# A change to a kernel

A Trainium2 kernel in raw Bass. Each change is traced through the code before it is run; then its result is given, and at the end why.

## The inputs

From the reference program:

~~~python
D_MODEL = 1024
BATCH = 1
SEQ = 512
DEPTH = 1
D_POOL = D_MODEL // 2
POOL_WINDOWS = (2, 4, 8, 16)
N_POOL_GROUPS = len(POOL_WINDOWS)
POOL_GROUP_DIM = D_POOL // N_POOL_GROUPS
V_HEAD_DIM = 64
N_HEADS = (D_MODEL // 2) // V_HEAD_DIM
D_ATTN = N_HEADS * V_HEAD_DIM
D_MIX = D_POOL + D_ATTN
QK_NOPE_DIM = 64
QK_ROPE_DIM = 32
QK_DIM = QK_NOPE_DIM + QK_ROPE_DIM
Q_LORA_RANK = D_MODEL // 4
KV_LORA_RANK = D_MODEL // 8
ROPE_THETA = 10000.0
Q_BLOCK = 128
D_IN_PROJ = D_POOL + Q_LORA_RANK + KV_LORA_RANK + QK_ROPE_DIM
N_EXPERTS = 32
TOP_K = 4
D_EXPERT = D_MODEL
SWIGLU_ALPHA = 1.702
SWIGLU_LIMIT = 7.0
MOE_BLOCK = 128
RMS_EPS = 1e-6
H_A = 4
DK_A = 128
DV_A = 128
W_A = H_A * DV_A
CONV_W = 4
CHUNK = 64
H_B = 4
R_KV = 128
DV_B = 128
W_B = H_B * DV_B
H_IDX = 8
D_IDX = 64
TOPK_MAX = 256
N_BUCKETS = 32
MAX_EXACT = 16
MAX_DIST = 128
EPS = 1e-6
SPLITS = (3 * W_A, W_A, H_A, H_A, H_B * R_KV, R_KV, W_B, H_IDX * D_IDX, D_IDX, H_IDX)
D_IN = 3792
def setup_inputs(seed=0):
    out = dict(first_inputs(seed))
    for name, value in second_inputs(seed + 1).items():
        if name != "x":
            out[name + "_2"] = value
    return out
def setup_inputs(seed=0):
    import zlib
    import numpy as np
    out = dict(_drawn_inputs(seed))
    spreads = {}
    factors = {'b_gate_up': 8.0,
     'b_down': 8.0,
     'b_ada_2': 4.433,
     'g_gdn_2': 14.35,
     'g_kv_2': 8.0,
     'rel_bias_2': 2.917,
     'g_post_2': 3.882}
    for name, (base, spread) in spreads.items():
        noise = np.random.default_rng([zlib.crc32(name.encode()), seed]).standard_normal(out[name].shape)
        drawn = base * np.exp(spread * noise) if base else spread * noise
        out[name] = __import__('jax').numpy.asarray(drawn.astype(out[name].dtype))
    for name, factor in factors.items():
        out[name] = (out[name] * factor).astype(out[name].dtype)
    return out
~~~

## The kernel

This version passes the check below. Parts that the changes do not touch are left out, as marked.

~~~python
import math
from contextlib import ExitStack
import numpy as np
import concourse.bass as bass
from concourse import mybir
P = 128
F32, BF16, F16 = mybir.dt.float32, mybir.dt.bfloat16, mybir.dt.float16
F32R = mybir.dt.float32r
I32, U32 = mybir.dt.int32, mybir.dt.uint32
ALU = mybir.AluOpType
ACT = mybir.ActivationFunctionType
AX = mybir.AxisListType.X
S, D = 512, 1024
T, KT = S // P, D // P
# ... lines 15 to 19 left out
QLAT, KVLAT = 256, 128
D_IN1 = D_POOL + QLAT + KVLAT + ROPE
E, TOPK, DE = 32, 4, 1024
ALPHA, LIMIT = 1.702, 7.0
# ... lines 24 to 30 stand in the diff
HA, HB, HI, DI = 4, 4, 8, 64
D_IN2 = 3792
CONV = 4
KEEP = 128
BUCKETS = 32
GROUPS2 = (3208, 0, 512, 1024, 2056, 1536, 2696)
VEC = {}
# ... lines 38 to 52 left out
def constants():
    c = np.zeros((P, NCON), np.float32)
    p = np.arange(P)
    part, free = p[:, None], p[None, :]
    def put(name, value, n):
        c[:, CON[name]:CON[name] + n] = value
    put("ident", part == free, P)
    put("ones", 1.0, P)
    put("upper", part <= free, P)
# ... lines 62 to 73 left out
    levels = np.zeros((P, 9 * P), np.float32)
# ... lines 75 to 88 left out
class Place:
    def __init__(self, base, at, end):
        self.base, self.at, self.end = base, at, end
    def align(self):
        self.at += -self.at % 8
        return self.at
    def take(self, *shape, dt=F32, parts=P):
        n = int(np.prod(shape))
        words = n if dt not in (BF16, F16) else (n + 1) // 2
        assert self.at + words <= self.end, (self.at, words, self.end)
        ap = self.base[0:parts, self.at:self.at + words]
        self.at += words
        if dt != F32:
            ap = ap.bitcast(dt)
        if len(shape) == 2:
            ap = ap.rearrange("p (a b) -> p a b", a=shape[0])
        if len(shape) == 3:
            ap = ap.rearrange("p (a b c) -> p a b c", a=shape[0], b=shape[1])
        return ap
RING = CHUNKS * 2048
REST = 28632
PARTS_AT = REST - 2 * (PARTS - EARLY) * 2048
def build(nc, a, out):
    with ExitStack() as ctx:
        sems, stages = {}, []
        def sig(name):
            if name not in sems:
                sems[name] = nc.alloc_semaphore(f"{name}_{len(stages)}")
            return sems[name]
# ... lines 118 to 122 left out
        ring = ctx.enter_context(nc.sbuf_tensor("ring", [P, RING], F32))
        rest = ctx.enter_context(nc.sbuf_tensor("rest", [P, REST], F32))
        base = {"ring": nc.sbuf_base - 4 * (RING + REST), "rest": nc.sbuf_base - 4 * REST}
        def rounded(name, where, at, n):
# ... lines 127 to 133 left out
        bank = [ctx.enter_context(nc.psum_tensor(f"bank{n}", [P, 512], F32)) for n in range(8)]
        keep = Place(rest, 0, REST)
# ... lines 136 to 160 left out
        m["bias_dram"] = nc.dram_tensor("bias_by_distance", [HB, S + P], F32, kind="Internal").ap()
# ... lines 162 to 170 left out
def col(m, name, n=0, parts=P):
    at = VEC[name] + n
# ... lines 173 to 184 left out
def first_block(nc, a, m):
    sig, bank, ring, rest, x = m["sig"], m["bank"], m["ring"], m["rest"], m["x"]
    keep = Place(rest, m["first_free"], REST)
# ... lines 188 to 192 left out
    hT = head.take(KT, S)
# ... lines 194 to 253 left out
    SCALE = QK ** -0.5
# ... lines 255 to 263 left out
    with nc.Block() as block:
        @block.sync
        def _(sp):
# ... lines 267 to 269 left out
            rows = [("g_attn", a["g_attn_norm"].rearrange("l (r q) -> (l r) q", q=P)),
# ... lines 271 to 287 left out
            for k in range(2):
                src = a["w_q_b"][0, k * P:(k + 1) * P, :].rearrange("p (h c) -> p h c", h=H1)
                sp.dma_start(w_q[:, k, :].rearrange("p (h c) -> p h c", h=H1), src[:, :, 0:NOPE]).then_inc(sig("w_q_loaded"), 16)
                sp.dma_start(w_qr[:, k, :].rearrange("p (h c) -> p h c", h=H1), src[:, :, NOPE:QK]).then_inc(sig("w_q_loaded"), 16)
            src = a["w_kv_b"][0].rearrange("p (h c) -> p h c", h=H1)
# ... lines 293 to 323 left out
        def _(pool):
# ... lines 325 to 330 left out
            for k in range(2):
                src = w_qr[:, k, :].rearrange("p (h c) -> p h c", h=H1)
                dst = w_swap[:, k, :].rearrange("p (h c) -> p h c", h=H1)
# ... lines 334 to 371 left out
        def _(act):
# ... lines 373 to 424 left out
            for i in range(N_ATT):
# ... lines 426 to 428 left out
                nc.scalar.activation(probs[:, i % 2, 0:keys(i)], bank[i % 2][:, 0:keys(i)], ACT.Exp,
                                     bias=rowmax[:, i:i + 1], scale=SCALE,
# ... lines 431 to 486 left out
        def _(pe):
# ... lines 488 to 682 left out
        def _(dve):
# ... lines 684 to 867 left out
            V.tensor_copy(f["index"], bank[0][:, 0:1]).then_inc(sig("first_index"), 1)
# ... lines 869 to 897 left out
def load_chunk(sp, a, m, e, c, slot):
    dst = m["ring"][0:P, slot * 2048:(slot + 1) * 2048]
    if c < 8:
        src = a["w_gate_up"][0, e].rearrange("(k p) n -> p k n", p=P)[:, c, :]
    else:
        src = a["w_down"][0, e].rearrange("(k p q) n -> p k (q n)", p=P, q=2)[:, c - 8, :]
    sp.dma_start(dst, src).then_inc(m["sig"](f"chunk_loaded{c}"), 16)
def load_extra_chunk(sp, a, m, e, c):
    dst = m["ring"][0:P, c * 2048:(c + 1) * 2048]
    if c < 8:
        half, k = c // 4, 2 * (c % 4)
        w = a["w_gate_up"][0, e].rearrange("(k p) (g n) -> p k g n", p=P, g=2)
        dst = dst.rearrange("p (k g n) -> p k g n", k=2, g=2)
        for q in range(2):
            sp.dma_start(dst[:, q], w[:, k + q, :, half * 512:(half + 1) * 512]).then_inc(m["sig"](f"X_chunk_loaded{c}"), 16)
    else:
        k = 2 * (c - 8)
        w = a["w_down"][0, e].rearrange("(k p) n -> p k n", p=P)
        dst = dst.rearrange("p (k n) -> p k n", k=2)
# ... lines 917 to 935 left out
        ins = V.tensor_tensor(by_choice[:, t], by_choice[:, t], repeat(work[:, t, :], TOPK), ALU.mult)
# ... lines 937 to 959 left out
def expert_places(m, keep):
    f = {}
    def pair(name):
        at = keep.align()
        f[name] = keep.take(KT, P)
        f[name + "_second"] = keep.take(KT, P)
        for n, part in enumerate(("_hi", "_lo")):
# ... lines 967 to 976 left out
    keep.at = m["late_end"]
# ... lines 978 to 995 left out
def experts(nc, a, m):
    sig, bank, ring = m["sig"], m["bank"], m["ring"]
# ... lines 998 to 1007 left out
    def part(i, c):
        return c - 4 if isinstance(i, int) and i == 0 and c >= PARTS else c % PARTS
    def wait_lo(eng, i, c):
        eng.wait_ge(sig("lo_ready"), CHUNKS * i + c + 1)
# ... lines 1012 to 1015 left out
    with nc.Block() as block:
        @block.sync
        def _(sp):
            sp.dma_start(m["b_down"], a["b_down"][0]).then_inc(sig("b_down_loaded"), 16)
            sp.sem_inc(sig("y_stored"), 16)
            def store_rows(e):
                sp.wait_ge(sig("y_ready"), e + 3)
                sp.dma_start(m["y_dram"][bass.ts(e, P), :], y).then_inc(sig("y_stored"), 16)
# ... lines 1024 to 1043 left out
                wait_lo(sp, E - 1, c)
                load_chunk(sp, a, m, E - 1, c, c % RAW)
            wait_used(sp, E - 1, 7)
            sp.dma_start(f["g_final"], a["g_final"].rearrange("(o n) -> o n", o=1).partition_broadcast(P)).then_inc(sig("g_final_loaded"), 16)
# ... lines 1048 to 1056 stand in the diff
        @block.gpsimd
        def _(pool):
            chain = Chain(pool, sig("B_pool_own"))
# ... lines 1060 to 1076 left out
            for n in range(T * TOPK):
                if n >= 8:
                    if n - 8 in BY_TENSOR:
                        pool.wait_ge(sig("last_summed"), 2 * ((n - 8) // TOPK) + 2)
                    else:
                        pool.wait_ge(sig("combined"), BY_VECTOR.index(n - 8) + 1)
                pool.indirect_dma_start(out=m["results"][n % 8], out_offset=None, in_=m["y_dram"],
                                        in_offset=bass.IndirectOffsetOnAxis(ap=m["dest"][:, n // TOPK, n % TOPK:n % TOPK + 1].bitcast(U32), axis=0)).then_inc(sig(f"result_loaded{n}"), 16)
# ... lines 1085 to 1091 left out
        def _(act):
            act.sem_inc(sig("y_ready"), 2)
            act.sem_inc(sig("hi_ready"), EARLY)
            def make_hi(i, c, loads, free=None, counts=1):
                act.wait_ge(sig(f"chunk_loaded{c}"), 16 * loads)
                if free is not None:
                    wait_used(act, *free)
                nc.scalar.activation(hi[part(i, c)], raw(c), ACT.Copy).then_inc(sig("hi_ready"), counts)
# ... lines 1100 to 1111 left out
            def copy_y(i):
# ... lines 1113 to 1115 left out
                nc.scalar.activation(y[:, 512:D], bank[7][:], ACT.Copy).then_inc(sig("y_ready"), 1)
# ... lines 1117 to 1185 left out
        def _(pe):
# ... lines 1187 to 1202 left out
            def gate_up(i, c, counts=1):
                wait_lo(pe, i, c)
                w_hi, w_lo = hi[part(i, c)], lo[part(i, c)]
# ... lines 1206 to 1209 left out
            def down(i, c, counts=1):
                wait_lo(pe, i, c)
                w_hi, w_lo = (w[c % PARTS].rearrange("p (k n) -> p k n", k=2) for w in (hi, lo))
# ... lines 1213 to 1243 left out
            def expert_bias(n):
                if n == 0:
                    pe.wait_ge(sig("b_down_loaded"), 16)
                    for h in range(2):
                        pe.wait_ge(sig(f"clipped{h}"), E)
                if n == 3:
                    pe.wait_ge(sig("last_hotT"), 1)
                if n == 6:
                    pe.wait_ge(sig("y_ready"), E + 2)
                if n == 4:
                    for h in range(2):
                        pe.wait_ge(sig(f"actT_lo{h}"), E)
                nc.tensor.matmul(bank[SUM_BANKS[n]][:], m["gateT"][:, n // 2, :], m["b_down"][:, (n % 2) * 512:(n % 2 + 1) * 512], start=True, stop=False, skip_group_check=True)
# ... lines 1257 to 1279 left out
            expert_bias(0)
            expert_bias(1)
# ... lines 1282 to 1291 left out
                    pe.wait_ge(sig(f"actT_lo{(c - 8) // 2}"), E)
                down(E, c)
            def last_rows(n):
# ... lines 1295 to 1318 stand in the diff
            pe_turned(nc, pe, m, "", 3)
            extra_pe(nc, pe, m, n_extra)
        @block.vector
        def _(dve):
# ... lines 1323 to 1327 left out
            def make_lo(i, c, counts=1):
                dve.wait_ge(sig("hi_ready"), CHUNKS * i + c + 1)
                V.tensor_tensor(lo[part(i, c)], raw(c), hi[part(i, c)].bitcast(F32), ALU.subtract).then_inc(sig("lo_ready"), counts)
            def list_of(e):
                for t in range(T):
                    ins = V.tensor_scalar(hot[:, t, :], iota, m["slot"][:, t, bass.ds(e, 1)], None, ALU.is_equal)
                ins.then_inc(sig("hot_ready"), 1)
            def index(n):
                dve.wait_ge(sig("index_done"), n - 1)
                V.tensor_copy(f["index"], bank[6][:, 0:1]).then_inc(sig("index_ready"), 1)
            def activate(i, before_last=None):
# ... lines 1339 to 1345 left out
                if before_last is not None:
# ... lines 1347 to 1350 left out
            def rows_lo(n):
                for h in range(2):
                    dve.wait_ge(sig(f"xT_hi{h}"), n)
                    V.tensor_tensor(flat(xT_lo, h), bank[5 - h][:], flat(xT_hi, h).bitcast(F32), ALU.subtract).then_inc(sig(f"xT_lo{h}"), 1)
            def act_lo(h, n):
                dve.wait_ge(sig(f"actT_hi{h}"), n)
                V.tensor_tensor(flat(actT_lo, h), bank[4 + h][:], flat(actT_hi, h).bitcast(F32), ALU.subtract).then_inc(sig(f"actT_lo{h}"), 1)
# ... lines 1358 to 1417 left out
            def add_row(n):
                t, at = n // TOPK, BY_VECTOR.index(n)
# ... lines 1420 to 1422 left out
                V.scalar_tensor_tensor(out=x[:, t, :], in0=m["results"][n % 8], scalar=m["gates"][:, t, n % TOPK:n % TOPK + 1], in1=x[:, t, :], op0=ALU.mult, op1=ALU.add).then_inc(sig("combined"), 1)
            def add_sums(t):
                dve.wait_ge(sig("combined"), len([n for n in BY_VECTOR if n // TOPK <= t]))
                for c in range(2):
# ... lines 1427 to 1429 left out
                    V.tensor_tensor(o, bank[SUM_BANKS[n]][:], o, ALU.add).then_inc(sig("x_summed"), 1)
# ... lines 1431 to 1453 left out
def act_squares(nc, act, m, pre, t):
    sig, A, xn, c = m["sig"], nc.scalar, m["f"]["xn"], slice(t, t + 1)
    act.wait_ge(sig(pre + "x_summed"), 2 * t + 2)
    A.activation(xn[t], m["x"][:, t, :], ACT.Square, accum_out=m["square_x"][:, c]).then_inc(sig(pre + "squares"), 1)
    act.wait_ge(sig(pre + "squares"), 2 * t + 1)
    act.wait_ge(sig(pre + "xg_ready"), t + 1)
    A.activation(xn[t], m["xg"][:, t, :], ACT.Square, accum_out=m["square_xg"][:, c]).then_inc(sig(pre + "squares"), 1)
def dve_scale_at(nc, dve, m, chain, pre, t):
    sig, V, c = m["sig"], nc.vector, slice(t, t + 1)
    dve.wait_ge(sig(pre + "squares"), 2 * t + 2)
    chain.link(V.scalar_tensor_tensor(out=m["scale_at"][:, c], in0=m["square_x"][:, c], scalar=EPS, in1=m["square_xg"][:, c], op0=ALU.mult, op1=ALU.add))
    V.tensor_scalar(m["scale_at"][:, c], m["scale_at"][:, c], 1.0 / D, EPS * EPS, ALU.mult, ALU.add).then_inc(sig(pre + "scale_at"), 1)
def pool_root(nc, pool, m, pre, t):
    sig, c = m["sig"], slice(t, t + 1)
    pool.wait_ge(sig(pre + "scale_at"), t + 1)
    nc.gpsimd.tensor_tensor(m["scale_xn"][:, c], m["scale_at"][:, c], m["half"], ALU.pow).then_inc(sig(pre + "scale_xn"), 1)
def pool_scale_x(nc, pool, m, chain, pre):
    pool.wait_ge(m["sig"](pre + "scale_at"), T)
    chain.link(nc.gpsimd.tensor_scalar(m["var_x"], m["square_x"], 1.0 / D, EPS, ALU.mult, ALU.add))
    return nc.gpsimd.tensor_tensor(m["scale_x"], m["var_x"], m["half"].broadcast_to([P, T]), ALU.pow)
def act_scaled(nc, act, m, pre, t):
    sig = m["sig"]
# ... lines 1476 to 1479 left out
    sig = m["sig"]
    dve.wait_ge(sig(pre + "scale_xn"), t + 1)
    nc.vector.tensor_scalar(m["f"]["xn"][t], m["xg"][:, t, :], m["scale_xn"][:, t:t + 1], None, ALU.mult).then_inc(sig(pre + "xn_by_vector"), 1)
def pe_turned(nc, pe, m, pre, t):
    sig, xn = m["sig"], m["f"]["xn"]
    if t < T - 1:
        pe.wait_ge(sig(pre + "xn_ready"), t + 1)
    else:
        pe.wait_ge(sig(pre + "xn_by_vector"), 1)
    for h in range(2):
        for k in range(4 * h, 4 * h + 4):
            ins = nc.tensor.transpose(m["bank"][SUM_BANKS[2 * t + h]][:, (k % 4) * P:(k % 4 + 1) * P], xn[t][:, k * P:(k + 1) * P], con(m, "ident", P))
        ins.then_inc(sig(pre + "hT_turned"), 1)
def act_turned(nc, act, m, pre, t):
    act.wait_ge(m["sig"](pre + "hT_turned"), 2 * t + 1)
    for k in range(4):
        ins = nc.scalar.activation(m["hT"][:, k, t * P:(t + 1) * P], m["bank"][SUM_BANKS[2 * t]][:, k * P:(k + 1) * P], ACT.Identity, bias=m["mod_shift"][:, k:k + 1], scale=m["mod_scale"][:, k:k + 1])
    return ins
def dve_turned(nc, dve, m, pre, t):
    dve.wait_ge(m["sig"](pre + "hT_turned"), 2 * t + 2)
    for k in range(4, KT):
        o = slice((k - 4) * P, (k - 3) * P)
# ... lines 1502 to 1509 stand in the diff
def extra_expert(eng, m, j):
    return eng.value_load(m["extra_i"][0:1, bass.ds(j, 1)], min_val=0, max_val=E - 1)
def wait_all_else(eng, m):
    sig = m["sig"]
# ... lines 1514 to 1517 left out
    for n in range(T * TOPK):
        eng.wait_ge(sig(f"result_loaded{n}"), 16)
def extra_sync(nc, sp, a, m, n):
# ... lines 1521 to 1527 stand in the diff
            e = extra_expert(sp, m, j)
# ... lines 1529 to 1537 stand in the diff
        wait_all_else(pool, m)
        with pool.Fori(0, n) as j:
            pool.wait_ge(sig("X_index_ready"), j + 1)
            pool.sem_inc(sig("X_gather_begins"), 1)
# ... lines 1542 to 1545 left out
def extra_act(nc, act, m, n):
    sig, bank, f = m["sig"], m["bank"], m["f"]
    xT, gate, sigm, actT, y, hot_gateT = (f[name] for name in ("xT", "gate", "sigm", "actT", "y", "hot_gateT"))
    act.sem_inc(sig("X_y_ready"), 1)
    with act.If(n > 0):
        wait_all_else(act, m)
        with act.Fori(0, n) as j:
# ... lines 1553 to 1564 left out
            nc.scalar.activation(y[:, 512:D], bank[7][:], ACT.Copy).then_inc(sig("X_y_ready"), 1)
            act.wait_ge(sig("X_hot_turned"), j + 1)
            nc.scalar.activation(hot_gateT.rearrange("p t n -> p (t n)"), bank[4][:], ACT.Copy).then_inc(sig("X_hotT_ready"), 1)
# ... lines 1568 to 1574 left out
def extra_pe(nc, pe, m, n):
    sig, bank, ring, f, ident = m["sig"], m["bank"], m["ring"], m["f"], con(m, "ident", P)
    hot, xg, xT, act_, actT, y, hot_gate, hot_gateT = (f[name] for name in ("hot", "xg", "xT", "act", "actT", "y", "hot_gate", "hot_gateT"))
# ... lines 1578 to 1634 left out
def extra_dve(nc, dve, m, n):
    sig, bank, f, iota, x = m["sig"], m["bank"], m["f"], con(m, "iota", P), m["x"]
# ... lines 1637 to 1639 left out
    with dve.If(n > 0):
        wait_all_else(dve, m)
        with dve.Fori(0, n) as j:
# ... lines 1643 to 1647 left out
            V.tensor_copy(f["index"], bank[6][:, 0:1]).then_inc(sig("X_index_ready"), 1)
# ... lines 1649 to 1659 left out
            for t in range(T):
                ins = V.tensor_scalar(hot_gate[:, t, :], hot[:, t, :], f["total"][:, t, bass.ds(e, 1)], None, ALU.mult)
# ... lines 1662 to 1678 left out
        for t in range(T):
            dve_turned(nc, dve, m, "X_", t)
def second_block(nc, a, m, out):
# ... lines 1682 to 1689 stand in the diff
    v_new = [u_sb[:, 0], LT[:, 1], LT[:, 3], LT[:, 1]]
    mid = Place(ring, 3 * 4096, 4 * 4096)
    hT = m["hT"]
    inverse, inverseT = mid.take(T, HA, P), mid.take(T, HA, P)
    mid = Place(ring, 3 * 4096, 4 * 4096)
# ... lines 1695 to 1714 stand in the diff
    taps = keep.take(2, S + 4)
    square = keep.take(2, S)
    var, inv, tmp = keep.take(S), keep.take(S), keep.take(S)
    bias = keep.take(HB, S)
# ... lines 1719 to 1721 left out
    beta, g, gc, eg, egl, gl, bg, s1, s2, s3 = (keep.take(T, 4) for _ in range(10))
    a_log, dt_bias = keep.take(4), keep.take(4)
    w_index = keep.take(T, HI)
    ss, ssv, ssi, sst, ss2 = (keep.take(T) for _ in range(5))
    best = keep.take(8)
    half = keep.take(1)
# ... lines 1728 to 1736 stand in the diff
    SCALE_B = P ** -0.5
    N_B = T * HB
# ... lines 1739 to 1744 stand in the diff
        @block.sync
        def _(sp):
            sp.dma_start(w_small[:, :, 0:72], a["w_in_2"][0, :, 3720:3792].rearrange("(k p) n -> p k n", p=P)).then_inc(sig("w_small_loaded"), 16)
            sp.dma_start(w_small[:, :, 72:80], a["w_in_2"][0, :, 2048:2056].rearrange("(k p) n -> p k n", p=P)).then_inc(sig("w_small_loaded"), 16)
            sp.dma_start(w_small[:, :, 80:208], a["w_in_2"][0, :, 2568:2696].rearrange("(k p) n -> p k n", p=P)).then_inc(sig("w_small_loaded"), 16)
# ... lines 1750 to 1773 stand in the diff
            for k in (2, 3, 4, 5, 6, 7, 0, 1):
                if k == 0:
                    sp.wait_ge(sig("inverseT_step"), 7 * T)
# ... lines 1777 to 1782 left out
        def _(pool):
            chain = Chain(pool, sig("D_pool_own"))
            pool.wait_ge(sig("half_ready"), 1)
            def root_of(v, y):
                return nc.gpsimd.tensor_tensor(y, v, half.broadcast_to([P, v.shape[1]]), ALU.pow)
            pool.wait_ge(sig("var_ready"), 1)
# ... lines 1789 to 1796 stand in the diff
                    pool.wait_ge(sig("chunks_ready"), t + 1)
                    pool.wait_ge(sig("qg_ready"), T)
                if 2 <= i < T + 2:
# ... lines 1800 to 1803 left out
                nc.gpsimd.tensor_tensor(step_L[:, i % 2], LT[:, t], repeat(levels[:, n, :], HA), ALU.mult).then_inc(sig("step_ready"), 1)
            def sum_bias(j):
                t, h = j // HB, j % HB
# ... lines 1807 to 1809 left out
                else:
                    pool.wait_ge(sig("bias_turned"), HB)
                    pool.wait_ge(sig("chosen"), 3)
                mask = negmask if t == 0 else score[t]
                nc.gpsimd.tensor_tensor(bias_sum[:, j % 2, 0:n], bias[:, h, 3 * P - t * P:3 * P - t * P + n], mask, ALU.add).then_inc(sig("bias_sum_ready"), 1)
            pool.wait_ge(sig("levels_loaded"), 16)
# ... lines 1816 to 1826 left out
            for t in range(T):
                pool.wait_ge(sig("o_var_ready"), t + 1)
                nc.gpsimd.tensor_tensor(o_scale[:, t, :], o_var[:, t, :], half.broadcast_to([P, HA]), ALU.pow).then_inc(sig("o_root"), 1)
# ... lines 1830 to 1833 left out
        def _(act):
            chain = Chain(act, sig("D_scalar_own"))
            A = nc.scalar
# ... lines 1837 to 1846 stand in the diff
                        act.wait_ge(sig("bias_row_done"), 1)
                        A.activation(bias_row[:, 0:S], bank[7][0:HB, :], ACT.Copy)
                        A.activation(bias_row[:, S:S + P], bank[6][0:HB, 0:P], ACT.Copy).then_inc(sig("bias_row_ready"), 1)
# ... lines 1850 to 1855 stand in the diff
            A.sem_inc(sig("small_ready"), 1)
            for t in range(T):
                src = bank[6 + t // 3][:, (t % 3) * 144 + 16:(t % 3) * 144 + 144]
                ins = A.activation(square[:, 0, t * P:(t + 1) * P], src, ACT.Square, accum_out=ss[:, t:t + 1])
            chain.link(ins)
            A.sem_inc(sig("ckv_squares"), 1)
            for i in range(3 * HI):
                t = 1 + i // HI
                n = (t + 1) * P
                if i == 10:
                    act.wait_ge(sig("ckv_turned"), 1)
                    A.activation(ckvT, bank[4][:], ACT.Copy).then_inc(sig("ckvT_ready"), 1)
# ... lines 1868 to 1870 left out
                A.activation(relu[:, i % 2, 0:n], bank[2 + i % 2][:, 0:n], ACT.Relu).then_inc(sig("relu_ready"), 1)
            act.wait_ge(sig("ab_ready"), 1)
            A.activation(beta, small[:, :, 8:12], ACT.Exp, scale=-1.0).then_inc(sig("b_exp"), 1)
            act.wait_ge(sig("decay_loaded"), 32)
            A.activation(a_log, a_log, ACT.Exp).then_inc(sig("a_exp"), 1)
            A.activation(s2, s2, ACT.Exp, scale=-1.0).then_inc(sig("ab_exp"), 1)
            act.wait_ge(sig("taps_zero"), 1)
            def tail_of(n):
                act.wait_ge(sig("conv_ready"), n + 1)
                act.wait_ge(sig("relu_read"), 3 * HI)
                A.activation(relu[:, n % 2, :], qkvT[:, n, :], ACT.Sigmoid).then_inc(sig("conv_sigm"), 1)
                if n < 8:
# ... lines 1883 to 1885 left out
                    A.activation(square[:, n % 2, :], qkvT[:, n, :], ACT.Square).then_inc(sig("qk_squared"), 1)
            for n in range(12):
                act.wait_ge(sig("tile_done"), 6 + n)
# ... lines 1889 to 1900 stand in the diff
                        act.wait_ge(sig("z_ready"), j - 1)
                    act.wait_ge(sig("tile_read"), i + 1)
                    act.wait_ge(sig("qk_summed"), 8)
                    A.activation(square[:, j % 2, :], dst, ACT.Sigmoid).then_inc(sig("z_sigm"), 1)
            for h in range(HB):
                act.wait_ge(sig("bias_done"), h + 1)
                A.activation(bias[:, h, :], bank[4 + h % 2][:], ACT.Copy).then_inc(sig("bias_turned"), 1)
            for t in range(T):
# ... lines 1909 to 1911 left out
                A.activation(decay_row[:, t % 2], bank[0 + 4 * (t % 2)][:].rearrange("p (h n) -> p h n", h=HA), ACT.Exp).then_inc(sig("decay_row_ready"), 1)
                A.activation(diff[:, t % 2], diff[:, t % 2], ACT.Exp).then_inc(sig("decay_ready"), 1)
                A.activation(egl[:, t, :], egl[:, t, :], ACT.Exp).then_inc(sig("egl_ready"), 1)
                if t == 0:
                    act.wait_ge(sig("gc_ready"), 1)
                    A.activation(eg, gc, ACT.Exp).then_inc(sig("eg_ready"), 1)
            def copy_cross(i):
                act.wait_ge(sig("cross_done"), i + 1 - T)
                act.wait_ge(sig("joined"), i - 1)
                A.activation(cross[:, i % 2], bank[0][:].rearrange("p (h n) -> p h n", h=HA), ACT.Copy).then_inc(sig("cross_ready"), 1)
            def exp_probs(j):
                n = (j // HB + 1) * P
# ... lines 1924 to 1926 left out
                A.activation(probs[:, j % 2, 0:n], logits[:, j % 2, 0:n], ACT.Exp, bias=rowmax[:, j:j + 1], accum_out=rowsum[:, j:j + 1]).then_inc(sig("probs_exp"), 1)
            def copy_probsT(j):
                n = (j // HB + 1) * P
# ... lines 1930 to 1932 left out
                A.activation(probsT[:, j % 2, 0:n], bank[6][:, 0:n], ACT.Copy).then_inc(sig("probsT_ready"), 1)
            def copy_ob(t):
                act.wait_ge(sig("weighed"), HB * (t + 1))
                if t >= 2:
                    act.wait_ge(sig("uv_done"), t - 1)
                A.activation(ob[t % 2], heads(7), ACT.Copy).then_inc(sig("ob_ready"), 1)
            act.wait_ge(sig("qg_ready"), T)
            for i in range(T, 7 * T):
# ... lines 1941 to 1946 left out
                if 2 <= j < N_B + 2 and (j - 2) % HB == HB - 1:
                    copy_ob((j - 2) // HB)
            def copy_wT(t):
                act.wait_ge(sig("uw_done"), t + 1)
                A.activation(wT[:, t], heads(6 + t % 2), ACT.Copy).then_inc(sig("wT_ready"), 1)
            def square_o(t):
# ... lines 1953 to 1956 left out
                A.activation(o_square[:, t % 2, :], bank[4][:], ACT.Square).then_inc(sig("o_squared"), 1)
# ... lines 1958 to 1964 left out
            for t in range(T):
                for c in range(2):
                    act.wait_ge(sig("mix_done"), 2 * t + c + 1)
                    A.activation(square[:, c, :], bank[OUT_BANKS[2 * (t % 2) + c]][:], ACT.Square, accum_out=(ss, ss2)[c][:, t:t + 1]).then_inc(sig("mix_squared"), 1)
                    act.wait_ge(sig("mix_squared"), 2 * t + c + 1)
        @block.tensor
        def _(pe):
            M = nc.tensor
            def tile(i, w, c0, n):
                if i >= 2:
                    pe.wait_ge(sig("tile_read"), i - 1)
# ... lines 1976 to 1988 stand in the diff
            pe.wait_ge(sig("w_small_loaded"), 48)
            tile(4, w_small, 0, DI)
            pe.wait_ge(sig("bias_row_ready"), 1)
            for t in range(T):
                o = bank[6 + t // 3][:, (t % 3) * 144:(t % 3) * 144 + 144]
                for k in range(KT):
                    ins = M.matmul(o, hT[:, k, t * P:(t + 1) * P], w_small[:, k, DI:208], start=(k == 0), stop=(k == KT - 1), skip_group_check=True)
                if t >= 2:
                    ins.then_inc(sig("small_done"), 1)
            pe.wait_ge(sig("tile_read"), 5)
            for i in range(3 * HI):
                t, h = 1 + i // HI, i % HI
                r = slice(64 * (h % 2), 64 * (h % 2) + 64)
                if i >= 2:
                    pe.wait_ge(sig("relu_ready"), i - 1)
                if i == 10:
                    pe.wait_ge(sig("ckv_ready"), 1)
                    for q in range(T):
                        ins = M.transpose(bank[4][:, q * P:(q + 1) * P], ckv[:, q, :], ident)
                    ins.then_inc(sig("ckv_turned"), 1)
                M.matmul(bank[2 + i % 2][:, 0:(t + 1) * P], iqT[r, h // 2, t * P:(t + 1) * P], ikT[r, 0:(t + 1) * P], start=True, stop=True).then_inc(sig("index_done"), 1)
            pe.wait_ge(sig("small_ready"), 1)
            def qk_sum(n):
                pe.wait_ge(sig("qk_squared"), n + 1)
                for t in range(T):
# ... lines 2014 to 2028 stand in the diff
                        for h in range(HA):
                            ins = M.matmul(bank[2 + t][:, h * P:(h + 1) * P], q_scale[:, t, h:h + 1].broadcast_to([P, P]), ident, start=True, stop=True, skip_group_check=True)
                        ins.then_inc(sig("q_rows"), 1)
            pe.wait_ge(sig("levels_loaded"), 16)
            pe.wait_ge(sig("bias_loaded"), 64)
            pe.wait_ge(sig("ckvT_ready"), 1)
            for h in range(HB):
# ... lines 2036 to 2039 left out
                M.matmul(bank[4 + h % 2][:], levels[:, 7, :], bias[:, h, :], start=True, stop=True).then_inc(sig("bias_done"), 1)
            pe.wait_ge(sig("g_ready"), 1)
            for t in range(T):
                ins = M.matmul(bank[6][:, 4 * t:4 * t + 4], upper, g[:, t, :], start=True, stop=True, skip_group_check=True)
            ins.then_inc(sig("gc_done"), 1)
            pe.wait_ge(sig("tile_read"), 29)
            pe.wait_ge(sig("q_scaled"), T)
            pe.wait_ge(sig("relu_ready"), 3 * HI)
            pe.wait_ge(sig("bias_turned"), HB)
            pe.wait_ge(sig("silu_ready"), 12)
            pe.wait_ge(sig("gc_ready"), 1)
            def chunk_products(t):
                b0, b1 = 4 * (t % 2), 4 * (t % 2) + 1
                c = slice(t * P, (t + 1) * P)
# ... lines 2054 to 2094 left out
            def b_logits(j):
# ... lines 2096 to 2098 left out
                if j >= HB + 3:
                    pe.wait_ge(sig("b_gated"), (j - 3) // HB)
# ... lines 2101 to 2231 left out
        def _(dve):
# ... lines 2233 to 2241 left out
            for i in range(3 * HI):
                t, h = 1 + i // HI, i % HI
                n = (t + 1) * P
                if i == 6:
                    dve.wait_ge(sig("ckv_root"), 1)
                    dve.wait_ge(sig("g_kv_loaded"), 16)
                    for q in range(T):
                        src = bank[6 + q // 3][:, (q % 3) * 144 + 16:(q % 3) * 144 + 144]
# ... lines 2250 to 2292 left out
                dve.wait_ge(sig("tile_read"), 6 + n)
# ... lines 2294 to 2311 left out
            for n in range(8):
                dst = (z_a, z_b)[n // 4][:, n % 4, :]
# ... lines 2314 to 2452 left out
            for t in range(T):
# ... lines 2454 to 2458 left out
                for c in range(2):
                    o = slice(c * 512, (c + 1) * 512)
                    part = (inv, tmp)[c]
# ... lines 2462 to 2467 left out
    sig, bank = m["sig"], m["bank"]
# ... lines 2469 to 2478 left out
        ins = nc.tensor.matmul(bank[4 + i % 2][:, o], cross[:, i % 2, h, :], turned, start=True, stop=True, skip_group_check=True)
# ... lines 2480 to 2484 left out
def kernel(**inputs):
# ... lines 2486 to 2491 left out
    table, levels, onehot = constants()
# ... lines 2493 to 2499 left out
~~~

## The check

Each version is built for the chip and then run in the instruction-level simulator with its race detector on. The run must end, and the outputs must be finite and agree with the reference within bounds. A version can fail by a data race, a semaphore race, a deadlock, NaN or inf, wrong values, a read of memory that it has not written, or a refusal by the build. The simulator fills memory that was never written with NaN and refuses most reads of bytes that still belong to an earlier tile.

## Change 1, to the kernel above

~~~diff
--- before.py
+++ after.py
@@ -24,7 +24,7 @@
 MAX_EXTRA = 16
 CHUNKS = 12
 SUM_BANKS = (2, 3, 1, 0, 4, 5, 6, 7)
-BY_TENSOR = (7, 10, 11, 14, 15)
+BY_TENSOR = (10, 11, 12, 14, 15)
 BY_VECTOR = tuple(n for n in range(16) if n not in BY_TENSOR)
 RAW, PARTS = 4, 6
 EARLY = 4
@@ -1048,9 +1048,8 @@
             store_rows(E - 2)
             for n in range(T * TOPK):
                 sp.wait_ge(sig(f"result_loaded{n}"), 16)
-            for n in range(2):
-                for c in (8 + 2 * n, 9 + 2 * n):
-                    wait_lo(sp, E, c)
+            for n in range(3):
+                wait_lo(sp, E, 8 + n)
                 load_columns(sp, a, m, n).then_inc(sig(f"slot_loaded{n}"), 16)
             sp.wait_ge(sig("y_stored"), 16 * E)
             extra_sync(nc, sp, a, m, extra_blocks(sp, m))
@@ -1295,24 +1294,30 @@
                 t, c = n // 2, n % 2
                 pe.wait_ge(sig("last_hotT"), 1)
                 pe.wait_ge(sig("y_ready"), E + 2)
+                alone = not [r for r in BY_TENSOR if r // TOPK == t]
+                ins = nc.tensor.matmul(bank[SUM_BANKS[n]][:], f["hot_gateT"][:, t, :], y[:, c * 512:(c + 1) * 512], start=False, stop=alone, skip_group_check=True)
+                if alone:
+                    ins.then_inc(sig("last_summed"), 1)
+            def result_rows(t):
                 rows = [r for r in BY_TENSOR if r // TOPK == t]
-                ins = nc.tensor.matmul(bank[SUM_BANKS[n]][:], f["hot_gateT"][:, t, :], y[:, c * 512:(c + 1) * 512], start=False, stop=not rows, skip_group_check=True)
+                pe.wait_ge(sig("diag_ready"), 1)
                 for r in rows:
-                    if c == 0:
-                        pe.wait_ge(sig("diag_ready"), 1)
-                        pe.wait_ge(sig(f"result_loaded{r}"), 16)
-                    ins = nc.tensor.matmul(bank[SUM_BANKS[n]][:], f["gate_diag"][:, BY_TENSOR.index(r), :], m["results"][r % 8][:, c * 512:(c + 1) * 512], start=False, stop=(r == rows[-1]), skip_group_check=True)
-                ins.then_inc(sig("last_summed"), 1)
+                    pe.wait_ge(sig(f"result_loaded{r}"), 16)
+                    for c in range(2):
+                        ins = nc.tensor.matmul(bank[SUM_BANKS[2 * t + c]][:], f["gate_diag"][:, BY_TENSOR.index(r), :], m["results"][r % 8][:, c * 512:(c + 1) * 512], start=False, stop=(r == rows[-1]), skip_group_check=True)
+                        if r == rows[-1]:
+                            ins.then_inc(sig("last_summed"), 1)
             expert_bias(2)
             expert_bias(3)
-            for t in range(T):
-                for c in range(2):
-                    last_rows(2 * t + c)
-                if 1 <= t < T - 1:
-                    expert_bias(2 * t + 2)
-                    expert_bias(2 * t + 3)
-                if t == T - 2:
-                    pe_turned(nc, pe, m, "", 0)
+            for n in range(4):
+                last_rows(n)
+            for n in range(4, 2 * T):
+                expert_bias(n)
+            for n in range(4, 2 * T):
+                last_rows(n)
+            result_rows(2)
+            pe_turned(nc, pe, m, "", 0)
+            result_rows(3)
             pe_turned(nc, pe, m, "", 1)
             pe_turned(nc, pe, m, "", 2)
             n_extra = extra_blocks(pe, m)
@@ -1502,8 +1507,9 @@
         ins = nc.vector.tensor_scalar(m["hT"][:, k, t * P:(t + 1) * P], m["bank"][SUM_BANKS[2 * t + 1]][:, o], m["mod_scale"][:, k:k + 1], m["mod_shift"][:, k:k + 1], ALU.mult, ALU.add)
     return ins
 def load_columns(sp, a, m, n):
-    dst = m["ring"][:, (n % 3) * 4096:(n % 3 + 1) * 4096].rearrange("p (k n) -> p k n", k=KT)
-    return sp.dma_start(dst, a["w_in_2"][0, :, GROUPS2[n]:GROUPS2[n] + 512].rearrange("(k p) n -> p k n", p=P))
+    at = GROUPS2[n // 2] + 256 * (n % 2)
+    dst = m["ring"][:, (n % 3) * 2048:(n % 3 + 1) * 2048].rearrange("p (k n) -> p k n", k=KT)
+    return sp.dma_start(dst, a["w_in_2"][0, :, at:at + 256].rearrange("(k p) n -> p k n", p=P))
 def extra_blocks(eng, m):
     eng.wait_ge(m["sig"]("blocks_stored"), 1)
     return eng.value_load(m["extra_i"][0:1, MAX_EXTRA:MAX_EXTRA + 1], min_val=0, max_val=MAX_EXTRA)
@@ -1521,7 +1527,7 @@
     sig, f = m["sig"], m["f"]
     with sp.If(n > 0):
         wait_all_else(sp, m)
-        for q in range(2):
+        for q in range(3):
             sp.wait_ge(sig(f"slot_loaded{q}"), 16)
         with sp.Fori(0, n) as j:
             sp.wait_ge(sig("X_down_done"), j + 1)
@@ -1529,9 +1535,9 @@
             for c in range(CHUNKS):
                 load_extra_chunk(sp, a, m, e, c)
         sp.wait_ge(sig("X_down_done"), n + 1)
-        for q in range(2):
+        for q in range(3):
             load_columns(sp, a, m, q).then_inc(sig("X_slots_loaded"), 16)
-        sp.wait_ge(sig("X_slots_loaded"), 32)
+        sp.wait_ge(sig("X_slots_loaded"), 48)
 def extra_pool(nc, pool, m, n):
     sig, f = m["sig"], m["f"]
     with pool.If(n > 0):
@@ -1682,8 +1688,11 @@
     sig, bank, ring, rest, x = m["sig"], m["bank"], m["ring"], m["rest"], m["x"]
     ident, ones, upper = con(m, "ident", P), con(m, "ones", P), con(m, "upper", P)
     negmask = con(m, "negmask", P)
-    front = Place(ring, 0, 3 * 4096)
-    slots = [front.take(KT, 512) for _ in range(3)]
+    def split(name, where, at):
+        return m["rounded"](name, where, at, 2048).rearrange("p (k n) -> p k n", n=2048 // KT)
+    halves = [ring[:, at:at + 2048].rearrange("p (k n) -> p k n", k=KT) for at in range(0, 3 * 2048, 2048)]
+    w_lo = [split(f"w_lo{n}", "ring", 2048 * n) for n in range(3)]
+    w_hi = [split(f"w_hi{n}", "ring", 2048 * (3 + n)) for n in range(2)]
     front = Place(ring, 0, 3 * 4096)
     LT, AT, kg, qgT, u_sb, wT = (front.take(T, HA, P) for _ in range(6))
     state = [None, LT[:, 0], LT[:, 2], LT[:, 0]]
@@ -1695,20 +1704,23 @@
     mixT = mid.take(HA, S)
     back = Place(ring, 4 * 4096, RING)
     qkvT = back.take(12, S)
-    iqT = back.take(4, S)
     back = Place(ring, 4 * 4096 + 12 * S, RING)
     step_L, cross = back.take(2, HA, P), back.take(2, HA, P)
     diff, decay_row = step_L, cross
     back = Place(ring, 4 * 4096, RING)
     w_out = back.take(KT, D)
     keep = Place(rest, m["first_free"], REST)
-    keep.take(4 * D)
+    keep.take(4 * D + 8)
     w_small = keep.take(KT, 208)
     tables = Place(rest, keep.at - KT * 208, keep.at)
     levels, w_uv = tables.take(9, P), tables.take(HB, P)
     z_a, z_b = keep.take(HA, S), keep.take(HB, S)
-    over_rows = Place(rest, m["first_free"], m["first_free"] + 4 * D)
-    q_bT, oT = over_rows.take(HB, S), over_rows.take(HA, S)
+    iqT = z_b
+    over_rows = Place(rest, m["first_free"], m["first_free"] + 4 * D + 8)
+    q_bT = over_rows.take(HB, S)
+    over_rows.align()
+    hT_hi = [part.rearrange("p (k n) -> p k n", k=4) for part in (m["rounded"]("hT_hi0", "rest", over_rows.at, 2048), m["rounded"]("hT_hi1", "ring", RING - 2048, 2048))]
+    hT_lo = [m["rounded"](f"hT_lo{n}", "ring", 3 * 4096 + 2048 * n, 2048).rearrange("p (k n) -> p k n", k=4) for n in range(2)]
     ikT, ckvT, ckv = keep.take(S), keep.take(S), keep.take(T, P)
     score = [None] + [keep.take((t + 1) * P) for t in range(1, T)]
     relu = keep.take(2, S)
@@ -1728,9 +1740,8 @@
     rowmax, rowsum, rowinv = (keep.take(16) for _ in range(3))
     qk_var, qk_scale = keep.take(T, 8), keep.take(T, 8)
     q_scale, k_scale, beta_k = qk_scale[:, :, 0:4], qk_scale[:, :, 4:8], keep.take(T, 4)
-    bucket_rows = rest[0:BUCKETS, m["first_free"] + 2048:m["first_free"] + 2048 + S + P]
-    rel_bias = rest[0:BUCKETS, m["first_free"] + 3072:m["first_free"] + 3076]
-    bias_row = rest[0:HB, m["first_free"] + 3200:m["first_free"] + 3200 + S + P]
+    before_z = z_a.rearrange("p h n -> p (h n)")
+    bucket_rows, rel_bias, bias_row = before_z[0:BUCKETS, 0:S + P], before_z[0:BUCKETS, S + P:S + P + HB], before_z[0:HB, D:D + S + P]
     bias_sum, logits, probs = relu, taps[:, :, 0:S], square
     ob = [part.rearrange("p (h n) -> p h n", h=HB) for part in (var, inv)]
     o_square, o_var, o_scale = taps[:, :, 0:S], s1, s2
@@ -1739,6 +1750,8 @@
     def heads(b):
         return bank[b][:].rearrange("p (h n) -> p h n", h=HA)
     OUT_BANKS = (2, 3, 6, 7)
+    def tiles_before(n):
+        return 2 * n if n <= 2 else 2 * n + 1
     def w_out_rows(k):
         return w_out[:, (k - 2) % KT, :]
     with nc.Block() as block:
@@ -1750,24 +1763,25 @@
             sp.dma_start(g_kv, a["g_kv_2"].partition_broadcast(P)).then_inc(sig("g_kv_loaded"), 16)
             sp.dma_start(a_log, a["a_log_2"].partition_broadcast(P)).then_inc(sig("decay_loaded"), 16)
             sp.dma_start(dt_bias, a["dt_bias_2"].partition_broadcast(P)).then_inc(sig("decay_loaded"), 16)
-            for n in range(2, len(GROUPS2)):
-                if n >= 3:
-                    sp.wait_ge(sig("tile_done"), 4 * (n - 2) + (1 if n > 3 else 0))
+            sp.dma_start(bucket_rows, a["buckets"]).then_inc(sig("buckets_loaded"), 16)
+            sp.dma_start(rel_bias, a["rel_bias_2"]).then_inc(sig("buckets_loaded"), 16)
+            def next_half(n):
+                sp.wait_ge(sig("tile_done"), tiles_before(n - 2))
                 load_columns(sp, a, m, n).then_inc(sig(f"slot_loaded{n % 3}"), 16)
-                if n == 2:
-                    sp.dma_start(bucket_rows, a["buckets"]).then_inc(sig("buckets_loaded"), 16)
-                    sp.dma_start(rel_bias, a["rel_bias_2"]).then_inc(sig("buckets_loaded"), 16)
-                    sp.wait_ge(sig("bias_row_ready"), 1)
-                    sp.dma_start(m["bias_dram"], bias_row).then_inc(sig("bias_stored"), 16)
-                    sp.wait_ge(sig("bias_stored"), 16)
-                    for h in range(HB):
-                        src = bass.AP(m["bias_dram"].tensor, h * (S + P), [[1, P], [1, S]])
-                        sp.dma_start(bias[:, h, :], src).then_inc(sig("bias_loaded"), 16)
-                if n == 3:
-                    sp.wait_ge(sig("small_done"), 2)
-                    sp.wait_ge(sig("tile_done"), 5)
-                    sp.dma_start(levels, a["levels"].rearrange("p (n c) -> p n c", n=9)).then_inc(sig("levels_loaded"), 16)
-                    sp.dma_start(w_uv, a["w_uv_2"][0].rearrange("h r d -> r h d")).then_inc(sig("w_uv_loaded"), 16)
+            next_half(3)
+            next_half(4)
+            sp.wait_ge(sig("bias_row_ready"), 1)
+            sp.dma_start(m["bias_dram"], bias_row).then_inc(sig("bias_stored"), 16)
+            sp.wait_ge(sig("bias_stored"), 16)
+            for h in range(HB):
+                src = bass.AP(m["bias_dram"].tensor, h * (S + P), [[1, P], [1, S]])
+                sp.dma_start(bias[:, h, :], src).then_inc(sig("bias_loaded"), 16)
+            sp.wait_ge(sig("small_done"), 2)
+            sp.wait_ge(sig("tile_done"), 5)
+            sp.dma_start(levels, a["levels"].rearrange("p (n c) -> p n c", n=9)).then_inc(sig("levels_loaded"), 16)
+            sp.dma_start(w_uv, a["w_uv_2"][0].rearrange("h r d -> r h d")).then_inc(sig("w_uv_loaded"), 16)
+            for n in range(5, 2 * len(GROUPS2)):
+                next_half(n)
             sp.wait_ge(sig("chunks_ready"), T)
             sp.wait_ge(sig("qg_ready"), T)
             sp.wait_ge(sig("kv_turned"), T)
@@ -1789,8 +1803,21 @@
             root_of(ssv, ssi).then_inc(sig("ckv_root"), 1)
             nc.gpsimd.memset(taps[:, 0, 0:3], 0.0)
             nc.gpsimd.memset(taps[:, 1, 0:3], 0.0).then_inc(sig("taps_zero"), 1)
+            def make_lo(n):
+                pool.wait_ge(sig("w_hi_ready"), n - 1)
+                nc.gpsimd.tensor_tensor(w_lo[n % 3], halves[n % 3], w_hi[n % 2].bitcast(F32), ALU.subtract).then_inc(sig("w_lo_ready"), 1)
+            make_lo(2)
+            make_lo(3)
+            pool.wait_ge(sig("small_done"), 2)
+            for n in range(2):
+                pool.wait_ge(sig("hT_hi_ready"), n + 1)
+                nc.gpsimd.tensor_tensor(hT_lo[n], hT[:, 4 * n:4 * n + 4, :], hT_hi[n].bitcast(F32), ALU.subtract).then_inc(sig("hT_lo_ready"), 1)
+            for n in range(4, 10):
+                make_lo(n)
             pool.wait_ge(sig("qk_var_ready"), 1)
             nc.gpsimd.tensor_tensor(qk_scale, qk_var, half.unsqueeze(2).broadcast_to([P, T, 8]), ALU.pow).then_inc(sig("qk_root"), 1)
+            for n in range(10, 2 * len(GROUPS2)):
+                make_lo(n)
             def step(i):
                 n, t = i // T, i % T
                 if n == 0:
@@ -1837,10 +1864,19 @@
             for t in range(T):
                 ins = A.activation(x[:, t, :], m["xg"][:, t, :], ACT.Copy, scale=m["scale_x"][:, t:t + 1])
             ins.then_inc(sig("x_normed"), 1)
+            def make_hi(n):
+                act.wait_ge(sig(f"slot_loaded{n % 3}"), 16 * (n // 3 + 1))
+                if n >= 4:
+                    act.wait_ge(sig("tile_done"), tiles_before(n - 1))
+                A.activation(w_hi[n % 2], halves[n % 3], ACT.Copy).then_inc(sig("w_hi_ready"), 1)
             for n in range(5):
                 act.wait_ge(sig("tile_done"), n + 1)
                 if n == 0:
                     act.wait_ge(sig("x_normed"), 1)
+                if n in (1, 2):
+                    A.activation(hT_hi[n - 1], hT[:, 4 * n - 4:4 * n, :], ACT.Copy).then_inc(sig("hT_hi_ready"), 1)
+                if n == 3:
+                    make_hi(2)
                 if n < 4:
                     A.activation(iqT[:, n, :], bank[n % 2][:], ACT.Copy).then_inc(sig("tile_read"), 1)
                     if n == 3:
@@ -1850,6 +1886,7 @@
                 else:
                     A.activation(ikT[0:64, :], bank[0][0:64, :], ACT.Copy)
                     A.activation(ikT[64:128, :], bank[0][0:64, :], ACT.Copy).then_inc(sig("tile_read"), 1)
+                    make_hi(3)
             act.wait_ge(sig("small_done"), 2)
             A.activation(small[:, 0:3, :], bank[6][:, 0:432].rearrange("p (t n) -> p t n", t=3)[:, :, 0:16], ACT.Copy)
             chain.link(A.activation(small[:, 3, :], bank[7][:, 0:16], ACT.Copy))
@@ -1889,12 +1926,18 @@
                 if n >= 2:
                     act.wait_ge(sig("conv_ready"), n - 1)
                 A.activation(taps[:, n % 2, 3:S + 3], bank[(5 + n) % 2][:], ACT.Copy).then_inc(sig("tile_read"), 1)
+                if n % 2 == 0 and n:
+                    make_hi(3 + n // 2)
                 tail_of(n)
             for n in range(12):
                 i = 17 + n
                 act.wait_ge(sig("tile_done"), i + 1)
                 dst = (q_bT, z_a, z_b)[n // 4][:, n % 4, :]
+                if n == 4:
+                    act.wait_ge(sig("bias_stored"), 16)
                 A.activation(dst, bank[i % 2][:], ACT.Copy).then_inc(sig("tile_read"), 1)
+                if n % 2 == 0 and 9 + n // 2 < 2 * len(GROUPS2):
+                    make_hi(9 + n // 2)
                 if n >= 4:
                     j = n - 4
                     if j >= 2:
@@ -1976,13 +2019,20 @@
                 for k in range(KT):
                     ins = M.matmul(bank[i % 2][0:n, :], w[:, k, c0:c0 + n], hT[:, k, :], start=(k == 0), stop=(k == KT - 1))
                 ins.then_inc(sig("tile_done"), 1)
-            def group(n, i):
-                pe.wait_ge(sig(f"slot_loaded{n % 3}"), 16 * (n // 3 + 1))
-                for c in range(4):
-                    tile(i + c, slots[n % 3], c * P, P)
-                    yield c
-            for _ in group(0, 0):
-                pass
+            def split_tile(n, c):
+                i = 2 * n + 1 + c
+                pe.wait_ge(sig("w_lo_ready"), n - 1)
+                pe.wait_ge(sig("hT_lo_ready"), 2)
+                pe.wait_ge(sig("tile_read"), i - 1)
+                o = slice(c * P, (c + 1) * P)
+                for k in range(KT):
+                    for w, h in ((w_hi[n % 2], hT_hi), (w_lo[n % 3], hT_hi), (w_hi[n % 2], hT_lo)):
+                        ins = M.matmul(bank[i % 2][:], w[:, k, o], h[k // 4][:, k % 4, :], start=(k == 0 and h is hT_hi and w is w_hi[n % 2]), stop=(k == KT - 1 and h is hT_lo))
+                ins.then_inc(sig("tile_done"), 1)
+            for n in range(2):
+                pe.wait_ge(sig(f"slot_loaded{n}"), 16)
+                for c in range(2):
+                    tile(2 * n + c, halves[n], c * P, P)
             pe.wait_ge(sig("buckets_loaded"), 32)
             M.matmul(bank[7][0:HB, :], rel_bias, bucket_rows[:, 0:S], start=True, stop=True)
             M.matmul(bank[6][0:HB, 0:P], rel_bias, bucket_rows[:, S:S + P], start=True, stop=True).then_inc(sig("bias_row_done"), 1)
@@ -2014,15 +2064,13 @@
                     at = 8 * t + n
                     ins = M.matmul(bank[7][:, at:at + 1], square[:, n % 2, t * P:(t + 1) * P], ones[:, 0:1], start=True, stop=True, skip_group_check=True)
                 ins.then_inc(sig("qk_summed"), 1)
-            for gr in range(3):
-                for c in group(1 + gr, 5 + 4 * gr):
-                    n = 4 * gr + c
-                    if 1 <= n <= 8:
-                        qk_sum(n - 1)
-            for gr in range(3):
-                for c in group(4 + gr, 17 + 4 * gr):
-                    pass
-                if gr == 0:
+            for n in range(12):
+                split_tile(2 + n // 2, n % 2)
+                if 1 <= n <= 8:
+                    qk_sum(n - 1)
+            for n in range(12):
+                split_tile(8 + n // 2, n % 2)
+                if n == 3:
                     pe.wait_ge(sig("scales_ready"), 1)
                     pe.wait_ge(sig("relu_ready"), 3 * HI)
                     for t in range(T):
~~~

### Trace

1. Hunks in order.
- Constants: `BY_TENSOR` becomes (10,11,12,14,15). `BY_VECTOR` is then 0..9 and 13.
- Sync, experts: three half-group loads, into ring words 0..2048, 2048..4096 and 4096..6144; `slot_loaded0..2`.
- PE, experts: `last_rows` split from `result_rows`; banks of `SUM_BANKS`, `last_summed`, `diag_ready`.
- `load_columns`: 256 columns, 2048 words per slot.
- `extra_sync`: three slots, `X_slots_loaded` 48.
- `second_block` buffers: `halves`, `w_lo`, `w_hi`, `hT_hi`, `hT_lo`. `iqT` on `z_b`, bias scratch on `z_a`, `oT` gone, 8 more words kept.
- Sync, second block: `next_half(3..13)`. Pool: `make_lo`, `hT_lo`. ACT: `make_hi`, `hT_hi`, a wait on `bias_stored`. PE: `split_tile`.

2. Gather reuse. Gather n=8..15 frees slot n-8, and n-8 is 0..7, none now in `BY_TENSOR`. So the wait is `combined` >= n-7, at most 8, with vector rows 0..7 at indices 0..7. Tensor rows 12, 14, 15 occupy slots 4, 6, 7, never reused. The diagonals still number five.

3. `last_summed`. For t=0 and 1, `alone` is true, giving 1,2,3,4. `result_rows(2)` (rows 10,11) increments at row 11 for c=0,1: 5,6. `result_rows(3)` (12,14,15) gives 7,8. Bias matmuls precede each bank's rows, so `start=True` comes first in banks 4..7. `expert_bias(6)` waits `y_ready` E+2 and `expert_bias(4)` waits `actT_lo`.

4. Can `pe_turned(0)` block row 3? It needs x rows 0 and 1, hence `last_summed` 4 and vector rows 0..7, none of which depends on `result_rows(3)`. Gathers 10 and 11 need `combined` 3 and 4 only. It closes; the exact vector order is in left-out lines.

5. Preloads. Half n overwrites raw slot n; chunks 8,9,10 sit in raw slots 0,1,2. `wait_lo(sp, E, 8 + n)` shows the lo of that chunk made, which itself waited for hi. Both readers are finished. In the extra branch three waits of 16 match, and 3 × 16 = 48.

6. `load_columns(n)`: `at = GROUPS2[n // 2] + 256 * (n % 2)`. n=0 is 3208, n=1 is 3464, n=13 is 2696+256=2952 to 3208. All lie within 3792. Destination [P,8,256] matches the source.

7. Refilling halves. `next_half(n)` waits `tile_done >= tiles_before(n-2)`. n=3: 2, after tiles 0,1 on halves[0]. n=4: 4. n=5: 7, since half 2 is tiles 5,6 after the small tile 4. n=13: `tiles_before(11)`=23, after half 10, whose last tile is 2·10+2=22. Each wait ends the previous user of slot n%3. `w_lo[n%3]` shares these bytes with the half, an elementwise in-place subtraction, and the same wait covers it.

8. `make_hi`. Calls: 2 at n=3, 3 at n=4, then 4..8 from even n=2..10, then 9..13 from n=0..8; `9 + n // 2 < 14` stops 14. The writes to `w_hi[n%2]` wait `tiles_before(n-1)`: n=4 gives 7, past half 2. The slot wait for n=5 is `slot_loaded2` >= 32, the second load of slot 2. Pool waits `w_hi_ready >= n-1`: n=2 gives 1, n=13 gives 12. PE waits `w_lo_ready >= n-1`, likewise.

9. Does the ring of waits lock? In the first twelve at n=2, ACT has seen `tile_done` 8; `make_hi(4)` needs 7 and load 4, which needs 4. At n=4 `make_hi(5)` needs load 5. SP reaches it after `bias_row_ready`, `small_done` and `tile_done` 5, none of which needs a split tile. PE's `qk_sum(n-1)` needs ACT's tail of tile n-1, whose earlier `make_hi` is already satisfied. No cycle.

10. Pool's stop at `qk_var_ready` sits after `make_lo(9)`. `make_hi(9)` follows tile 17 (half 8), whose lo is made. PE stops for `scales_ready` after n=3, i.e. half 9 done, so it needs lo 9 only. `qk_summed` reaches 8 earlier, at n=8 of the first twelve. Pool then passes and makes 10. Closed, narrowly: lo 10 is not needed before `scales_ready`.

11. `split_tile` arithmetic. Start is true only for k=0, w_hi with hT_hi; the second product fails the `w is w_hi` test and the third fails `h is hT_hi`. Stop is k=7 with hT_lo. The terms are hi·hi, lo·hi, hi·lo. The output is 512 fp32 columns, one bank as the Trainium skill's "PSUM — Partial Sum Buffer" demands. i=2n+1+c: half 2 is 5,6 and half 13 is 27,28, total 29 tiles, matching `tile_read` 29. Banks i%2 match ACT's `(5 + n) % 2` and `i % 2`.

12. `hT_lo` at ring 12288..16384 is 4096 words, the size of `hT`. The location of `hT` is left out. If they coincide, the subtraction is in place, element by element, and `small_done` 2 orders it behind all full-precision reads by PE; ACT's reads are ordered by `hT_hi_ready`. If separate, it lands where `inverse` comes later. Either way the printed reads are covered.

13. `hT_hi[1]` takes ring 22528..24576, where `iqT` was, and is written after ACT's `x_normed` wait. `step_L`, `cross` (and `diff`, `decay_row` on the same words) reuse it only behind `tile_read` 29. `hT_hi[0]` needs 2048 + at most 7 + 2048 words of 4104. It fits.

14. `w_hi` covers 6144..10240, later `qgT` and `u_sb`. Could either be written before the last tile? `eg` depends on `gc_done`, issued on PE behind all tiles. The Trainium skill, "TensorE: Matmul & The Clock Gate", states matmuls complete in program order, so `gc_done` implies those reads are over. The vector lines writing `kg`, `qgT` and `u_sb` are left out.

15. `z_a` scratch: buckets 0..640, rel_bias 640..644, bias_row 1024..1664, inside 2048. The first `z_a` write (n=4) waits `bias_stored` 16, which follows PE's bucket reads. `iqT = z_b`: the index matmuls precede the split tiles, and `z_b` is written at n=8 after `tile_done` 26. Closed.

16. Operands: Pool touches SBUF only in `make_lo` and the hT subtraction. Partitions stay core-local, so the core-skew warning does not bite; cross-engine readers wait on semaphores.

17. `oT` loses its definition. No printed line uses it, but the lines that would are left out. The extra 8 words are 32 bytes; the total cannot be formed.

18. Weighing: no printed fault was found. The riskiest new access is the in-place `w_lo[n % 3]` over the half being refilled, closed by `sp.wait_ge(sig("tile_done"), tiles_before(n - 2))`. Residual doubt is an unseen use of `oT` and unseen early writes over `w_hi`. The forecast is a pass.

Verdict before the run: it passes the check (chance of passing: 77 in 100).

### Result

The version passed the check. It also gave the right result on a Trainium2 chip.

## Why change 1 passed

A near version failed with a data race:

~~~text
PsumBankConflict: PSUM bank conflict (core 0): Activation READ(bank1) and the earlier PE WRITE(bank1) both use PSUM bank 1, partitions 0-31, and nothing orders them: the earlier instruction is PE instruction #6114 and engine Activation is only synchronized with PE instructions through #6112.
Prior Instruction I-5354 :  PE Matmult out=[dt.float32@bank1_set:[[512, 128], [1, 512]]] in=[dt.float32r@hT_hi0_4420_set:[[2048, 128], [1, 512]], dt.float32r@w_lo2_4417_set+128:[[2048, 128], [1, 128]]] start_tensor_calc=False stop_tensor_calc=False tile_size=(128, 128) tile_position=(0, 0) 
[cut]
~~~

From that version to this one:

~~~diff
--- before.py
+++ after.py
@@ -2021,5 +2021,5 @@
                 ins.then_inc(sig("tile_done"), 1)
             def split_tile(n, c):
-                i = tiles_before(n) + c
+                i = 2 * n + 1 + c
                 pe.wait_ge(sig("w_lo_ready"), n - 1)
                 pe.wait_ge(sig("hT_lo_ready"), 2)
~~~

The easiest place to break is the tile numbering in `split_tile`. Its number `i` picks both the bank, `bank[i % 2]`, and the wait, `tile_read` at `i - 1`. Tile 4 (`tile(4, w_small, 0, DI)`) comes before half 2, so half 2 must be tiles 5 and 6, as `i = 2 * n + 1 + c` gives: banks 1 and 0. ACT agrees. For n=0 it waits for `tile_done` 6 and reads `bank[(5 + n) % 2]`, bank 1. The tile that next overwrites bank 1 is number 7, and it waits for `tile_read` 6.

The near version used `tiles_before(n) + c`. That helper returns `2 * n` for n <= 2, so only half 2 changed, to 4 and 5. Its first tile went to bank 0 and its second to bank 1. The first raised `tile_done` to 6 and released ACT onto bank 1 while the second was still writing there. The message names this pair: an Activation read of bank 1 against a PE matmul on bank 1 with operand `w_lo2` at offset +128, which is half 2, c=1.

The deciding rule comes from the message (an unordered pair on one bank and partitions 0-31) and agrees with the skill page on PSUM, which requires a guard by bank and quadrant.

The trace in hindsight. The forecast was right. Step 11 decided it: "half 2 is 5,6 and half 13 is 27,28", total 29, with banks matched to ACT's `(5 + n) % 2`. That is exactly what the near version broke. Steps 4, 12, 13, 14 and 17 leaned partly on left-out lines: the vector order, the place of `hT`, the writers of the reused ring words and uses of `oT`. The pass settles for the simulator that the missing `oT` does no harm, that the 32 extra bytes fit, and that no early write over `w_hi` was reported. The chip's right result is separate evidence for the output there.

To carry over. When a tile number selects both a PSUM bank and a semaphore wait, recount it across any odd tile inserted between groups and match it to the reader's bank formula. A helper that counts tiles finished before a group need not give that group's first number at the boundary.
